# A change to a kernel

A Trainium2 kernel in Tile for eight cores. Each change is traced through the code before it is run; then its result is given, and at the end why.

## The inputs

From the reference program:

~~~python
D_MODEL = 2048
BATCH = 1
SEQ = 256
DEPTH = 1
MLA_HEADS = 8
Q_LORA = 512
KV_LORA = 512
QK_NOPE = 128
QK_ROPE = 64
V_DIM = 128
ROPE_THETA = 10000.0
Q_BLOCK = 128
DIL_HEADS = 8
DIL_DIM = 128
DIL_PATTERNS = ((128, 1), (512, 4), (2048, 16))
DIL_BLOCK = 64
N_BRANCH = 2
D_FF = -(-8 * D_MODEL // (3 * 256)) * 256
RMS_EPS = 1e-6
NEG_INF = -1e30
D_IN = Q_LORA + KV_LORA + QK_ROPE + 3 * DIL_HEADS * DIL_DIM + N_BRANCH * D_MODEL
kernel_name = "hybrid_mla_dilated_gated_encoder"
_drawn_inputs = setup_float32
def setup_float32(seed: int = 0) -> dict:
    key = jax.random.key(0)
    ks = jax.random.split(key, 22)
    def dense(k, fan_in, fan_out):
        return jax.random.normal(k, (DEPTH, fan_in, fan_out), jnp.float32) * fan_in ** -0.5
    def gain(k, n):
        return 1.0 + 0.05 * jax.random.normal(k, (DEPTH, n), jnp.float32)
    return {
        "x": jax.random.normal(ks[0], (BATCH, SEQ, D_MODEL), jnp.float32),
        "g_mix": gain(ks[1], D_MODEL),
        "w_in": dense(ks[2], D_MODEL, D_IN),
        "b_gate": 0.02 * jax.random.normal(ks[3], (DEPTH, N_BRANCH * D_MODEL), jnp.float32),
        "g_cq": gain(ks[4], Q_LORA),
        "w_uq": dense(ks[5], Q_LORA, MLA_HEADS * (QK_NOPE + QK_ROPE)),
        "g_ckv": gain(ks[6], KV_LORA),
        "w_ukv": dense(ks[7], KV_LORA, MLA_HEADS * (QK_NOPE + V_DIM)),
        "g_q_nope": gain(ks[8], QK_NOPE),
        "g_q_rope": gain(ks[9], QK_ROPE),
        "g_k_nope": gain(ks[10], QK_NOPE),
        "g_k_rope": gain(ks[11], QK_ROPE),
        "g_q_dil": gain(ks[12], DIL_DIM),
        "g_k_dil": gain(ks[13], DIL_DIM),
        "w_o_mla": dense(ks[14], MLA_HEADS * V_DIM, D_MODEL),
        "w_o_dil": dense(ks[15], DIL_HEADS * DIL_DIM, D_MODEL),
        "w_o": dense(ks[16], D_MODEL, D_MODEL),
        "g_ffn": gain(ks[17], D_MODEL),
        "w_gate_up": dense(ks[18], D_MODEL, 2 * D_FF),
        "w_down": dense(ks[19], D_FF, D_MODEL),
    }
def setup_float32(seed=0):
    import zlib
    import numpy as np
    out = dict(_drawn_inputs(seed))
    spreads = {}
    factors = {'g_mix': 3.71,
     'b_gate': 8.0,
     'g_cq': 8.0,
     'g_ckv': 8.0,
     'g_q_nope': 8.0,
     'g_q_rope': 8.0,
     'g_k_nope': 8.0,
     'g_k_rope': 8.0,
     'g_q_dil': 8.0,
     'g_k_dil': 8.0,
     'g_ffn': 7.393}
    for name, (base, spread) in spreads.items():
        noise = np.random.default_rng([zlib.crc32(name.encode()), seed]).standard_normal(out[name].shape)
        drawn = base * np.exp(spread * noise) if base else spread * noise
        out[name] = __import__('jax').numpy.asarray(drawn.astype(out[name].dtype))
    for name, factor in factors.items():
        out[name] = (out[name] * factor).astype(out[name].dtype)
    return out
def setup_inputs():
    return {k: jnp.asarray(v).astype(jnp.bfloat16) for k, v in setup_float32(0).items()}
~~~

## The kernel

This version passes the check below.

~~~python
import numpy as np
from concourse import mybir
import concourse.bass as bass
from concourse.libnrt import TRN2_NUM_CORES_PER_NODE
from concourse.replica_groups import get_cc_xor_peer_info
F32 = mybir.dt.float32
F16 = mybir.dt.float16
BF = mybir.dt.bfloat16
ACT = mybir.ActivationFunctionType
ALU = mybir.AluOpType
AX = mybir.AxisListType
EPS = 1e-6
CORES = ("core_a", "core_b", "hbm")
def input_shard_spec():
    col = (None, None, CORES)
    return {
        "w_uq": col,
        "w_ukv": col,
        "w_o_mla": col,
        "w_o_dil": col,
        "w_o": col,
        "w_down": col,
        "g_ffn": (None, CORES),
    }
def _consts():
    inv = (np.float32(10000.0) ** (-np.arange(0, 64, 2, dtype=np.float32) / np.float32(64))).astype(np.float32)
    ang = np.arange(256, dtype=np.float32)[:, None] * inv[None, :]
    cos, sin = np.cos(ang).astype(np.float32), np.sin(ang).astype(np.float32)
    rope = np.concatenate([cos, cos, -sin, sin], axis=1).reshape(2, 128, 128).transpose(1, 0, 2).reshape(128, 256)
    i = np.arange(256)
    d = np.abs(i[:, None] - i[None, :])
    cnt = (d <= 64).astype(np.float64) + (d % 4 == 0) + (d % 16 == 0)
    bias = np.stack([
        np.where(cnt > 0, -(2.0 ** -(h + 1)) * d + np.log(np.maximum(cnt, 1)), -1e30) for h in range(8)
    ]).astype(np.float32)
    return np.eye(128, dtype=np.float16), np.ascontiguousarray(rope), np.ascontiguousarray(bias)
def kernel(tc, ins, outs):
    with tc.manual_schedule(engines={mybir.EngineType.PE, mybir.EngineType.SP, mybir.EngineType.Activation, mybir.EngineType.DVE, mybir.EngineType.Pool}):
        _kernel(tc, ins, outs)
def _kernel(tc, ins, outs):
    nc = tc.nc
    out = outs[0]
    id_np, rope_np, bias_np = _consts()
    id_d = nc.inline_tensor(id_np, name="id_tab")
    rope_d = nc.inline_tensor(rope_np, name="rope_tab")
    bias_d = nc.inline_tensor(bias_np, name="bias_tab")
    PE, V, A, G = nc.tensor, nc.vector, nc.scalar, nc.gpsimd
    with tc.sbuf_pool(name="sb", bufs=1) as sb, tc.psum_pool(name="ps", bufs=1) as pp:
        def ps(bank, shape, dt=F32):
            return pp.tile(shape, dt, name=f"ps{bank}", tag=f"b{bank}")
        SYNC = mybir.DependencyInfo(mybir.DependencyClass.Sync, mybir.DependencyReason.DATA)
        id16 = sb.tile([128, 128], F16, name="id16")
        xt = sb.tile([128, 2, 2048], BF, name="xt", tag="wo")
        xv = ins["x"][0].rearrange("(b p) c -> p b c", p=128)
        nc.sync.dma_start(out=xt[:, 0, :], in_=xv[:, 0, :])
        A.dma_start(out=id16[:], in_=id_d[:, :])
        A.dma_start(out=xt[:, 1, :], in_=xv[:, 1, :])
        vec = sb.tile([16, 128], BF, name="vec")
        vec2 = sb.tile([18, 128], BF, name="vec2")
        rows = lambda n: ins[n][0].rearrange("(a b) -> a b", b=128)
        A.dma_start(out=vec[:], in_=rows("g_mix"))
        pid = nc.sync.partition_id()
        par = V.partition_id() % 2
        own, other = par * 128, (1 - par) * 128
        G.dma_start(out=vec2[0:4, :], in_=rows("g_cq"))
        G.dma_start(out=vec2[4:8, :], in_=rows("g_ckv"))
        for i, n in enumerate(("g_q_dil", "g_k_dil", "g_q_nope", "g_k_nope")):
            G.dma_start(out=vec2[8 + i:9 + i, :], in_=rows(n))
        G.dma_start(out=vec2[12:14, :], in_=rows("g_ffn"))
        grow = sb.tile([1, 128], BF, name="grow")
        G.dma_start(out=grow[:, 0:64], in_=ins["g_q_rope"][0:1, :])
        G.dma_start(out=grow[:, 64:128], in_=ins["g_k_rope"][0:1, :])
        win = ins["w_in"][0].rearrange("(k p) c -> p k c", p=128)
        wc = sb.tile([128, 16, 128], BF, name="wc", tag="wc")
        reg = sb.tile([128, 15360], BF, name="reg")
        wqk = reg[:, 0:4096].rearrange("p (k c) -> p k c", k=8)
        wv = reg[:, 4096:6144].rearrange("p (k c) -> p k c", k=8)
        wg = reg[:, 7168:15360].rearrange("p (k s c) -> p k s c", k=16, s=2)
        wkr = sb.tile([128, 16, 8], BF, name="wkr")
        wuq = sb.tile([128, 4, 192], BF, name="wuq")
        wukv = sb.tile([128, 4, 256], BF, name="wukv")
        bias = sb.tile([128, 2, 256], F32, name="bias", tag="bias")
        rope = sb.tile([128, 2, 128], F32, name="rope")
        wod = sb.tile([128, 8, 256], BF, name="wod")
        woa = sb.tile([128, 8, 256], BF, name="woa", tag="woa")
        xr = sb.tile([128, 2, 256], BF, name="xr")
        wgu0 = sb.tile([128, 16, 2, 320], BF, name="wgu0")
        wgu1 = reg[:, 0:12288].rearrange("p (k s c) -> p k s c", k=16, s=2)
        wdn = sb.tile([128, 8, 5, 256], BF, name="wdn")
        done = []
        W = 4
        def load(out, in_, after=None):
            d = nc.sync.dma_start(out=out, in_=in_)
            if len(done) >= W:
                tc.add_manual_dep(d.ins, done[-W].ins.name, SYNC, reason="queue depth")
            if after is not None:
                tc.add_manual_dep(d.ins, after.ins.name, SYNC, reason="queue order")
            done.append(d)
        def halves(n=2):
            return [slice(h * (16 // n), (h + 1) * (16 // n)) for h in range(n)]
        for ks in halves():
            load(wc[:, ks, :], win[:, ks, bass.ds(pid * 128, 128)])
        bg = ins["b_gate"][0].rearrange("(s c) -> s c", s=2)
        load(vec2[14:18, :], bg[:, bass.ds(pid * 256, 256)].rearrange("s (a b) -> s a b", b=128))
        def load_pair(dst, j, after=None):
            load(dst, win[:, bass.ds(pid % 2 * 8, 8), bass.ds(pid // 2 * 256 + (1088 + 1024 * j), 256)], after)
        def load_g(s):
            for ks in halves():
                load(wg[:, ks, s, :], win[:, ks, bass.ds(pid * 256 + (4160 + 2048 * s), 256)])
        for j in range(2):
            load_pair(wqk[:, :, j * 256:(j + 1) * 256], j)
        load(wkr[:], win[:, :, bass.ds(pid * 8 + 1024, 8)])
        load(wuq[:], ins["w_uq"][0].rearrange("(k p) c -> p k c", p=128))
        load(wukv[:], ins["w_ukv"][0].rearrange("(k p) c -> p k c", p=128))
        qkm = sb.tile([128, 4, 256], F16, name="qkm")
        epsc = sb.tile([128, 1], F32, name="epsc")
        ones = sb.tile([128, 128], F32, name="ones")
        onesb = sb.tile([128, 128], BF, name="onesb")
        warm = sb.tile([128, 512], BF, name="warm")
        V.memset(warm[:], 0.0)
        V.memset(epsc[:], EPS)
        V.memset(ones[:], 1.0)
        V.memset(onesb[:], 1.0)
        V.memset(qkm[:], 0.0)
        A.preload_act_table_set("natural_log_exp_and_others")
        idbf = sb.tile([128, 128], BF, name="idbf")
        call = sb.tile([128, 8, 128], F32, name="call")
        call16 = call[:].bitcast(F16)
        callb = call[:].bitcast(BF)
        cst = sb.tile([128, 8, 18], F32, name="cst")
        stall = sb.tile([128, 8, 2], F32, name="stall")
        oall = [sb.tile([128, 8, 256], BF, name=f"oall{i}") for i in range(2)]
        zall = [sb.tile([128, 8, 256], BF, name=f"zall{i}") for i in range(2)]
        h2 = sb.tile([128, 2, 8, 256], BF, name="h2")
        a5 = sb.tile([128, 8, 256], BF, name="a5")
        o2 = sb.tile([64, 8, 256], BF, name="o2")
        rqk = sb.tile([128, 2, 2, 128], F16, name="rqk")
        rv = sb.tile([128, 2, 128], F16, name="rv")
        h2all = [h2[:, i] for i in range(2)]
        aall = [oall[0][:], oall[1][:], zall[0][:], zall[1][:], callb, a5[0:64]]
        outall = [h2[:, i] for i in range(2)]
        stages = [call, cst, stall, *oall, *zall, h2, a5, o2, rqk, rv]
        with tc.collective(replica_groups=[list(range(8))], shared_outs=[d[:] for d in stages], sems=20) as cc:
            nsem = [0]
            def gather(dst, src):
                sem = cc.sems[nsem[0]]
                nsem[0] += 1
                inc = cc.remote_dma_broadcast_einops(dst, src, remote_sem=sem, repeat="R p f -> S p R f")
                cc.wait_inc(sem, inc, acquire=[dst])
            def swap(dst, src):
                sem = cc.sems[nsem[0]]
                nsem[0] += 1
                for arm in tc.SwitchCoreId([mybir.EngineType.Pool], n=TRN2_NUM_CORES_PER_NODE):
                    peer = get_cc_xor_peer_info(arm.logical, 1, node_id_4=arm.node_id_4)
                    cc.remote_dma(dst, src, remote_sem=sem, pid=peer.peer_pid, routing_id=peer.peer_routing_id, dma_engine_mask=peer.peer_dma_mask)
                cc.wait_inc(sem, 16, acquire=[dst])
            def keep_warm(bank, n):
                p = ps(bank, [128, 512])
                for _ in range(n):
                    PE.matmul(p[:], warm[:, 0:128], warm[:], start=True, stop=True)
            keep_warm(6, 10)
            hT = sb.tile([128, 16, 256], F16, name="hT")
            sx = sb.tile([128, 2, 2], F32, name="sx")
            rx = sb.tile([128, 2], F32, name="rx")
            dg = sb.tile([128, 2, 128], F16, name="dg")
            jka = sb.tile([128, 1024], BF, name="jka", tag="jka")
            jkv = sb.tile([128, 1152], BF, name="jkv", tag="jkv")
            def squares(tb, n):
                A.activation(jka[:, 0:n], xt[:, tb, 0:n], ACT.Square, accum_out=sx[:, tb, 0:1])
                V.scalar_tensor_tensor(jkv[:, 0:2048 - n], xt[:, tb, n:2048], 1.0, xt[:, tb, n:2048], ALU.mult, ALU.mult, accum_out=sx[:, tb, 1:2])
            def diag(tb):
                V.scalar_tensor_tensor(rx[:, tb:tb + 1], sx[:, tb, 0:1], 2048 * EPS, sx[:, tb, 1:2], ALU.add, ALU.add)
                A.activation(rx[:, tb:tb + 1], rx[:, tb:tb + 1], ACT.Ln, scale=1.0 / 2048)
                A.activation(rx[:, tb:tb + 1], rx[:, tb:tb + 1], ACT.Exp, scale=-0.5)
                A.mul(dg[:, tb, :], id16[:], rx[:, tb:tb + 1])
            def turn(tb, q, on_v):
                ts = slice(tb * 128, (tb + 1) * 128)
                p_x = ps(tb * 4 + q, [128, 4, 128])
                for j in range(4):
                    k = q * 4 + j
                    PE.matmul(p_x[:, j, :], xt[:, tb, k * 128:(k + 1) * 128], dg[:, tb, :], start=True, stop=True)
                if on_v:
                    V.tensor_tensor(hT[:, q * 4:q * 4 + 4, ts], p_x[:], gm[:, q * 4:q * 4 + 4].unsqueeze(2).broadcast_to([128, 4, 128]), ALU.mult)
                else:
                    for j in range(4):
                        k = q * 4 + j
                        A.mul(hT[:, k, ts], p_x[:, j, :], gm[:, k:k + 1])
            squares(0, 1024)
            diag(0)
            V.tensor_copy(idbf[:], id16[:])
            p_v = ps(7, [128, 16], BF)
            PE.transpose(p_v[:], vec[:], idbf[0:16, 0:16])
            gm = sb.tile([128, 16], F32, name="gm")
            squares(1, 960)
            V.tensor_copy(gm[:], p_v[:])
            diag(1)
            turn(0, 0, True)
            turn(0, 1, False)
            turn(0, 2, True)
            turn(0, 3, False)
            keep_warm(6, 4)
            turn(1, 0, True)
            turn(1, 1, False)
            turn(1, 2, True)
            turn(1, 3, True)
            def hsta(k, tb):
                return hT[:, k, tb * 128:(tb + 1) * 128]
            p_c = ps(0, [128, 256])
            for k in range(16):
                PE.matmul(p_c[:], wc[:, k, :], hT[:, k, :], start=k == 0, stop=k == 15)
            p_s = ps(1, [128, 18])
            p_v2 = ps(7, [128, 18], BF)
            PE.transpose(p_v2[:], vec2[:], idbf[0:18, 0:18])
            vT = sb.tile([128, 18], F32, name="vT")
            p_gr = ps(6, [128, 128])
            PE.matmul(p_gr[:], onesb[0:1, :], grow[:], start=True, stop=True)
            for tb in range(2):
                for k in range(16):
                    PE.matmul(p_s[:, 2 + 8 * tb:10 + 8 * tb], hsta(k, tb), wkr[:, k, :], start=k == 0, stop=k == 15)
            pay = sb.tile([128, 128], F32, name="pay")
            pay16 = pay[:].bitcast(F16)
            csq = sb.tile([128, 256], BF, name="csq")
            hown = sb.tile([128, 8, 256], F16, name="hown")
            V.tensor_copy(hown[:], hT[:, bass.ds(par * 8, 8), :])
            pay_i = V.tensor_copy(pay16, p_c[:])
            gather(call[:], pay[:])
            A.activation(csq[:], pay16, ACT.Square)
            for tb in range(2):
                PE.matmul(p_s[:, tb:tb + 1], csq[:, tb * 128:(tb + 1) * 128], onesb[:, 0:1], start=True, stop=True)
            pst = sb.tile([128, 18], F32, name="pst")
            pi = V.tensor_copy(pst[:], p_s[:])
            gather(cst[:], pst[:])
            V.tensor_copy(vT[:], p_v2[:])
            gr = sb.tile([128, 2, 64], F32, name="gr")
            A.copy(gr[:], p_gr[:].rearrange("p (a b) -> p a b", a=2))
            hb = sb.tile([128, 4], F32, name="hb")
            V.tensor_scalar(hb[:], vT[:, 14:18], 0.5, None, ALU.mult)
            gg = sb.tile([128, 2], F32, name="gg")
            V.tensor_tensor(gg[:], vT[:, 8:12:2], vT[:, 9:12:2], ALU.mult)
            wuq16 = sb.tile([128, 4, 192], F16, name="wuq16")
            wukv16 = sb.tile([128, 4, 256], F16, name="wukv16")
            def fold(k):
                V.tensor_scalar(wuq16[:, k, 0:64], wuq[:, k, 128:192], vT[:, k:k + 1], None, ALU.mult)
                V.tensor_scalar(wuq16[:, k, 64:192], wuq[:, k, 0:128], vT[:, k:k + 1], None, ALU.mult)
                V.tensor_scalar(wukv16[:, k, :], wukv[:, k, :], vT[:, 4 + k:5 + k], None, ALU.mult)
            fold(0)
            p_qk = [ps(2 + tb, [128, 2, 256]) for tb in range(2)]
            p_vd = ps(0, [128, 2, 256])
            pqk = sb.tile([128, 2, 2, 128], F16, name="pqk")
            pv_ = sb.tile([128, 2, 128], F16, name="pv_")
            def mm_qk(tb):
                for k in range(8):
                    PE.matmul(p_qk[tb][:], hown[:, k, tb * 128:(tb + 1) * 128], wqk[:, k, :].rearrange("p (j c) -> p j c", j=2), start=k == 0, stop=k == 7)
            mm_qk(0)
            for k in range(1, 4):
                fold(k)
            mm_qk(1)
            load(rope[:], rope_d[:, :].rearrange("p (b f) -> p b f", b=2), pay_i)
            load_pair(wv[:], 2, pi)
            load_g(0)
            load(bias[:], bias_d[bass.ds(pid, 1), :, :].rearrange("o (b p) f -> p (o b) f", p=128))
            load_g(1)
            load(wod[:], ins["w_o_dil"][0].rearrange("(k p) c -> p k c", p=128))
            load(woa[:], ins["w_o_mla"][0].rearrange("(k p) c -> p k c", p=128))
            ropeg = sb.tile([128, 4, 128], F32, name="ropeg")
            for i in range(2):
                for lo, hi, g0 in ((0, 64, 0), (64, 96, 32), (96, 128, 0)):
                    G.tensor_tensor(ropeg[:, 2 * i:2 * i + 2, lo:hi], rope[:, :, lo:hi], gr[:, i:i + 1, g0:g0 + hi - lo].broadcast_to([128, 2, hi - lo]), ALU.mult)
            p_m = [ps(4 + tb, [128, 448]) for tb in range(2)]
            for tb in range(2):
                for k in range(4):
                    PE.matmul(p_m[tb][:, 0:192], call16[:, k, tb * 128:(tb + 1) * 128], wuq16[:, k, :], start=k == 0, stop=k == 3)
                for k in range(4):
                    PE.matmul(p_m[tb][:, 192:448], call16[:, 4 + k, tb * 128:(tb + 1) * 128], wukv16[:, k, :], start=k == 0, stop=k == 3)
            for tb in range(2):
                for k in range(8):
                    PE.matmul(p_vd[:, tb, :], hown[:, k, tb * 128:(tb + 1) * 128], wv[:, k, :], start=k == 0, stop=k == 7)
            ms = sb.tile([128, 10], F32, name="ms")
            rm = sb.tile([128, 10], F32, name="rm")
            rn = sb.tile([128, 4, 64], F32, name="rn")
            t1 = sb.tile([128, 4, 64], F32, name="ro1")
            t2 = sb.tile([128, 4, 64], F32, name="ro2")
            vm = sb.tile([128, 2, 128], BF, name="vm")
            sqr = sb.tile([128, 2, 64], F32, name="sqr")
            mc = sb.tile([128, 2, 2], F32, name="mc")
            sqm = sb.tile([128, 2, 320], F32, name="sqm", tag="jka")
            kr = cst[:, :, 2:18].rearrange("p r (b j) -> p b r j", b=2)
            def rope_mix(i):
                ii = slice(i, i + 2)
                V.tensor_tensor(t1[:, ii], rn[:, ii], ropeg[:, ii, 0:64], ALU.mult)
                V.tensor_tensor(t2[:, ii, 0:32], rn[:, ii, 32:64], ropeg[:, ii, 64:96], ALU.mult)
                V.tensor_tensor(t2[:, ii, 32:64], rn[:, ii, 0:32], ropeg[:, ii, 96:128], ALU.mult)
                V.tensor_tensor(qkm[:, ii, 128:192], t1[:, ii], t2[:, ii], ALU.add)
            for tb in range(2):
                A.activation(sqr[:, tb, :].rearrange("p (r j) -> p r j", r=8), kr[:, tb], ACT.Square, scale=64.0 ** -0.5)
            V.tensor_reduce(mc[:], cst[:, :, 0:2].rearrange("p (g r) b -> p g b r", g=2), AX.X, ALU.add)
            V.tensor_reduce(ms[:, 8:10], sqr[:], AX.X, ALU.add)
            A.activation(rm[:, 8:10], ms[:, 8:10], ACT.Ln, bias=epsc[:])
            A.activation(rm[:, 8:10], rm[:, 8:10], ACT.Exp, scale=-0.5)
            mc2 = sb.tile([128, 2, 2], F32, name="mc2")
            V.tensor_scalar(mc2[:], mc[:], 1.0 / 512, EPS, ALU.mult, ALU.add)
            eq = sb.tile([128, 2, 3], F32, name="eq")
            for i, g in enumerate((1, 0, 0)):
                V.tensor_scalar(eq[:, :, i], mc2[:, g, :], EPS, None, ALU.mult)
            V.tensor_copy(ms[:, 6:8], mc2[:, 1, :])
            def m_squares(tb):
                A.activation(sqm[:, tb, 64:320], p_m[tb][:, 64:320], ACT.Square, scale=128.0 ** -0.5)
                A.activation(sqm[:, tb, 0:64], p_m[tb][:, 0:64], ACT.Square, scale=64.0 ** -0.5)
            def m_sums(tb):
                V.tensor_reduce(ms[:, 3 * tb + 1:3 * tb + 3], sqm[:, tb, 64:320].rearrange("p (a b) -> p a b", a=2), AX.X, ALU.add)
                V.tensor_reduce(ms[:, 3 * tb:3 * tb + 1], sqm[:, tb, 0:64], AX.X, ALU.add)
            for tb in range(2):
                V.tensor_copy(pqk[:, tb], p_qk[tb][:, :, bass.ds(other, 128)])
            swap(rqk[:], pqk[:])
            gpid = G.partition_id()
            G.tensor_copy(xr[:], xt[:, :, bass.ds(gpid * 256, 256)])
            m_squares(0)
            for tb in range(2):
                V.tensor_scalar(rn[:, 2 + tb, :].rearrange("p (r j) -> p r j", r=8), kr[:, tb], rm[:, 8 + tb:9 + tb], None, ALU.mult)
            rope_mix(2)
            m_sums(0)
            m_squares(1)
            qkd = sb.tile([128, 2, 2, 128], F16, name="qkd")
            kd = sb.tile([128, 2, 128], F16, name="kd")
            vd = sb.tile([128, 2, 128], BF, name="vd")
            md = sb.tile([128, 2, 2], F32, name="md")
            rd = sb.tile([128, 2, 2], F32, name="rd")
            sqd = sb.tile([128, 2, 2, 128], F32, name="sqd", tag="wc")
            rqs = sb.tile([128, 2], F32, name="rqs")
            for tb in range(2):
                V.tensor_tensor(qkd[:, tb], p_qk[tb][:, :, bass.ds(own, 128)], rqk[:, tb], ALU.add)
            V.tensor_copy(pv_[:], p_vd[:, :, bass.ds(other, 128)])
            swap(rv[:], pv_[:])
            for j in (1, 0):
                for tb in range(2):
                    A.activation(sqd[:, tb, j, :], qkd[:, tb, j, :], ACT.Square, scale=128.0 ** -0.5, accum_out=md[:, j, tb:tb + 1])
            A.activation(rd[:], md[:], ACT.Ln, bias=epsc[:])
            A.activation(rd[:], rd[:], ACT.Exp, scale=-0.5)
            m_sums(1)
            msv = ms[:, 0:6].rearrange("p (b i) -> p b i", b=2)
            V.tensor_tensor(msv[:, :, 0:2], msv[:, :, 0:2], eq[:, :, 1:3], ALU.add)
            V.tensor_tensor(ms[:, 2:6:3], ms[:, 2:6:3], eq[:, :, 0], ALU.add)
            A.activation(rm[:, 0:8], ms[:, 0:8], ACT.Ln)
            A.activation(rm[:, 0:8], rm[:, 0:8], ACT.Exp, scale=-0.5)
            for tb in range(2):
                V.tensor_scalar(kd[:, tb, :], qkd[:, tb, 1, :], rd[:, 1, tb:tb + 1], None, ALU.mult)
            V.tensor_scalar(rqs[:], rd[:, 0, :], 128.0 ** -0.5, None, ALU.mult)
            V.tensor_scalar(qkm[:, 0, 0:128], p_m[0][:, 64:192], rm[:, 1:2], None, ALU.mult)
            A.mul(qkm[:, 1, 0:128], p_m[1][:, 64:192], rm[:, 4:5])
            for tb in range(2):
                V.tensor_scalar(rn[:, tb, :], p_m[tb][:, 0:64], rm[:, 3 * tb:3 * tb + 1], None, ALU.mult)
            for tb in range(2):
                A.mul(qkm[:, 2 + tb, 0:128], p_m[tb][:, 192:320], rm[:, 2 + 3 * tb:3 + 3 * tb])
            rope_mix(0)
            for tb in range(2):
                A.mul(vm[:, tb, :], p_m[tb][:, 320:448], rm[:, 6 + tb:7 + tb])
            gt = sb.tile([128, 2, 2, 256], F32, name="gt")
            gorder = [(0, 0), (0, 1), (1, 0), (1, 1)]
            p_gt = {}
            def gate(i, lo, hi):
                s, ct = gorder[i]
                if lo == 0:
                    p_gt[i] = ps((1, 0, 2)[i], [128, 256])
                for k in range(lo, hi):
                    PE.matmul(p_gt[i][:], wg[:, k, s, ct * 128:(ct + 1) * 128], hT[:, k, :], start=k == 0, stop=k == 15)
            def gate_out(i, func):
                s, ct = gorder[i]
                A.activation(gt[:, s, ct, :], p_gt[i][:], func, scale=0.5, bias=hb[:, 2 * s + ct:2 * s + ct + 1])
            p_mt = [ps(7, [128, 2, 256], F16), ps(6, [128, 2, 256], F16)]
            def mtr(i, h):
                for tb in range(2):
                    PE.transpose(p_mt[h][:, i, tb * 128:(tb + 1) * 128], qkm[:, 2 * i + tb, h * 128:(h + 1) * 128], id16[:])
            mT = sb.tile([128, 2, 2, 256], F16, name="mT")
            prm = sb.tile([128, 2, 256], F16, name="prm")
            prd = sb.tile([128, 2, 256], F16, name="prd")
            td = sb.tile([128, 2, 256], F32, name="td", tag="jkv")
            sm = sb.tile([128, 4, 4], F32, name="sm")
            scm = 192.0 ** -0.5
            gate(0, 0, 8)
            p_dt = ps(2, [128, 2, 256], F16)
            for tb in range(2):
                PE.transpose(p_dt[:, 0, tb * 128:(tb + 1) * 128], qkd[:, tb, 0, :], id16[:])
            for tb in range(2):
                PE.transpose(p_dt[:, 1, tb * 128:(tb + 1) * 128], kd[:, tb, :], id16[:])
            dT = sb.tile([128, 2, 256], F16, name="dT")
            V.tensor_scalar(dT[:, 0, :], p_dt[:, 0, :], gg[:, 0:1], None, ALU.mult)
            V.tensor_copy(dT[:, 1, :], p_dt[:, 1, :])
            V.tensor_tensor(vd[:], p_vd[:, :, bass.ds(own, 128)], rv[:], ALU.add)
            gate(0, 8, 16)
            p_sd = ps(3, [128, 2, 256])
            for qb in range(2):
                PE.matmul(p_sd[:, qb, :], dT[:, 0, qb * 128:(qb + 1) * 128], dT[:, 1, :], start=True, stop=True)
            mtr(0, 0)
            mtr(1, 0)
            mtr(0, 1)
            mtr(1, 1)
            A.mul(mT[:, 0, 0, :], p_mt[0][:, 0, :], gg[:, 1:2])
            A.copy(mT[:, 0, 1, :], p_mt[0][:, 1, :])
            for qb in range(2):
                V.scalar_tensor_tensor(td[:, qb, :], p_sd[:, qb, :], rqs[:, qb:qb + 1], bias[:, qb, :], ALU.mult, ALU.add)
                V.tensor_reduce(sm[:, 1, 2 + qb:3 + qb], td[:, qb, :], AX.X, ALU.max, negate=True)
                if qb == 0:
                    V.tensor_copy(mT[:, 1, :, :], p_mt[1][:])
                A.activation(prd[:, qb, :], td[:, qb, :], ACT.Exp, bias=sm[:, 1, 2 + qb:3 + qb], accum_out=sm[:, 2, 2 + qb:3 + qb])
            gate(1, 0, 8)
            p_ms = [ps(4 + qb, [128, 256]) for qb in range(2)]
            for qb in range(2):
                for h in range(2):
                    PE.matmul(p_ms[qb][:], mT[:, h, 0, qb * 128:(qb + 1) * 128], mT[:, h, 1, :], start=h == 0, stop=h == 1)
            V.reciprocal(sm[:, 3, 2:4], sm[:, 2, 2:4])
            for qb in range(2):
                V.tensor_scalar(prd[:, qb, :], prd[:, qb, :], sm[:, 3, 2 + qb:3 + qb], None, ALU.mult)
            for qb in range(2):
                V.tensor_reduce(sm[:, 0, qb:qb + 1], p_ms[qb][:], AX.X, ALU.max)
                V.tensor_scalar(sm[:, 1, qb:qb + 1], sm[:, 0, qb:qb + 1], -scm, None, ALU.mult)
                A.activation(prm[:, qb, :], p_ms[qb][:], ACT.Exp, bias=sm[:, 1, qb:qb + 1], scale=scm, accum_out=sm[:, 2, qb:qb + 1])
            def ptr(pr, banks, name, eng):
                pT = sb.tile([128, 2, 256], F16, name=f"pT_{name}")
                for kb in range(2):
                    p_pt = ps(banks[kb], [128, 256], F16)
                    for qb in range(2):
                        PE.transpose(p_pt[:, qb * 128:(qb + 1) * 128], pr[:, qb, kb * 128:(kb + 1) * 128], id16[:])
                    if eng == "a":
                        A.copy(pT[:, kb, :], p_pt[:])
                    else:
                        V.tensor_copy(pT[:, kb, :], p_pt[:])
                return pT
            def pv(pT, v, bank, dst, eng):
                p_o = ps(bank, [128, 256])
                for kb in range(2):
                    PE.matmul(p_o[:], v[:, kb, :], pT[:, kb, :], start=kb == 0, stop=kb == 1)
                return A.copy(dst, p_o[:]) if eng == "a" else V.tensor_copy(dst, p_o[:])
            oa = sb.tile([128, 256], BF, name="oa")
            ob = sb.tile([128, 256], BF, name="ob")
            gate(1, 8, 12)
            pTd = ptr(prd, (3, 7), "d", "v")
            gate(1, 12, 16)
            obi = pv(pTd, vd, 6, ob[:], "a")
            gather(oall[1][:], ob[:])
            V.reciprocal(sm[:, 3, 0:2], sm[:, 2, 0:2])
            for qb in range(2):
                V.tensor_scalar(prm[:, qb, :], prm[:, qb, :], sm[:, 3, qb:qb + 1], None, ALU.mult)
            A.preload_act_table_set("exp_and_others")
            gate(2, 0, 8)
            pTm = ptr(prm, (4, 5), "m", "v")
            gate(2, 8, 12)
            oai = pv(pTm, vm, 7, oa[:], "v")
            gather(oall[0][:], oa[:])
            gate_out(0, ACT.Tanh)
            gate_out(1, ACT.Tanh)
            gate(2, 12, 16)
            gate_out(2, ACT.Tanh)
            p_xr = ps(3, [128, 2, 256], BF)
            for ct in range(2):
                for tb in range(2):
                    PE.transpose(p_xr[:, ct, tb * 128:(tb + 1) * 128], xr[:, tb, ct * 128:(ct + 1) * 128], idbf[:])
            xT = sb.tile([128, 2, 256], F32, name="xT")
            A.copy(xT[:], p_xr[:])
            wo = sb.tile([128, 16, 256], BF, name="wo", tag="wo")
            wo_d = ins["w_o"][0].rearrange("(k p) c -> p k c", p=128)
            for ks in halves():
                load(wo[:, ks, :], wo_d[:, ks, :])
            wgu_d = ins["w_gate_up"][0].rearrange("(k p) c -> p k c", p=128)
            CH = [slice(4 * c, 4 * c + 4) for c in range(4)]
            def load_gu0(c, after):
                for s in range(2):
                    load(wgu0[:, CH[c], s, :], wgu_d[:, CH[c], bass.ds(pid * 704 + 5632 * s, 320)], after)
            def load_gu1(c, after):
                for s in range(2):
                    load(wgu1[:, CH[c], s, :], wgu_d[:, CH[c], bass.ds(pid * 704 + (320 + 5632 * s), 384)], after)
            T = [slice(0, 128), slice(128, 256)]
            xTg = sb.tile([128, 2, 256], F32, name="xTg")
            gfh = sb.tile([128, 2], F32, name="gfh")
            V.tensor_scalar(gfh[:], vT[:, 12:14], 0.5, None, ALU.mult)
            for ct in range(2):
                V.tensor_scalar(xTg[:, ct, :], xT[:, ct, :], vT[:, 12 + ct:13 + ct], None, ALU.mult)
            zi = {}
            def gate3(tb):
                p = ps(tb, [128, 256])
                for k in range(16):
                    PE.matmul(p[:, T[tb]], wg[:, k, 1, 128:256], hT[:, k, T[tb]], start=k == 0, stop=k == 15)
                A.activation(gt[:, 1, 1, T[tb]], p[:, T[tb]], ACT.Tanh, scale=0.5, bias=hb[:, 3:4])
            def y_z(tb):
                zz = {}
                for s in (1, 0):
                    w = (woa, wod)[s]
                    p = ps(4 + 2 * s + tb, [128, 2, 128])
                    for ct in range(2):
                        for h in range(8):
                            PE.matmul(p[:, ct, :], w[:, h, ct * 128:(ct + 1) * 128], oall[s][:, h, T[tb]], start=h == 0, stop=h == 7)
                    zz[s] = sb.tile([128, 2, 128], F32, name=f"zz{s}{tb}", tag="tmp", bufs=6)
                    V.scalar_tensor_tensor(zz[s][:], gt[:, s, :, T[tb]], 1.0, p[:], ALU.add, ALU.mult)
                z = sb.tile([128, 2, 128], BF, name=f"z{tb}")
                zi[tb] = V.tensor_tensor(z[:], zz[0][:], zz[1][:], ALU.add)
                gather(zall[tb][:], z[:].rearrange("p c t -> p (c t)"))
            load_gu0(0, None)
            load_gu0(1, obi)
            load_gu0(2, oai)
            gate3(0)
            y_z(0)
            load_gu0(3, zi[0])
            gate3(1)
            y_z(1)
            x1 = sb.tile([128, 2, 256], F32, name="x1", tag="bias")
            x1q = sb.tile([128, 2, 256], BF, name="x1q", tag="jkv")
            p_st = ps(1, [128, 2])
            p_w = [ps(2 + tb, [128, 2, 128]) for tb in range(2)]
            hgi = {}
            def w_o(tb):
                for ct in range(2):
                    for k in range(16):
                        PE.matmul(p_w[tb][:, ct, :], wo[:, k, ct * 128:(ct + 1) * 128], zall[tb][:, k // 2, T[k % 2]], start=k == 0, stop=k == 15)
                hg = sb.tile([128, 2, 128], BF, name=f"hg{tb}")
                for ct in range(2):
                    hgi[tb] = V.scalar_tensor_tensor(hg[:, ct, :], p_w[tb][:, ct, :], gfh[:, ct:ct + 1], xTg[:, ct, T[tb]], ALU.mult, ALU.add)
                gather(h2all[tb], hg[:].rearrange("p c t -> p (c t)"))
            w_o(0)
            load_gu1(0, zi[1])
            load_gu1(1, hgi[0])
            w_o(1)
            load_gu1(2, hgi[1])
            load_gu1(3, hgi[1])
            for tb in range(2):
                V.scalar_tensor_tensor(x1[:, :, T[tb]], p_w[tb][:], 0.5, xT[:, :, T[tb]], ALU.mult, ALU.add)
                A.activation(x1q[:, :, T[tb]], x1[:, :, T[tb]], ACT.Square)
            st = sb.tile([128, 2], F32, name="st")
            def stats():
                for tb in range(2):
                    for ct in range(2):
                        PE.matmul(p_st[:, tb:tb + 1], x1q[:, ct, T[tb]], onesb[:, 0:1], start=ct == 0, stop=ct == 1)
                V.tensor_copy(st[:], p_st[:])
                gather(stall[:], st[:])
            def gu_mm(p, w, c, tb=None):
                for k in range(4 * c, 4 * c + 4):
                    if tb is None:
                        PE.matmul(p[:].rearrange("p (b t) -> p b t", b=2), w(k), h2[:, :, k // 2, T[k % 2]], start=k == 0, stop=k == 15)
                    else:
                        PE.matmul(p[:, T[tb]], w(k), h2[:, tb, k // 2, T[k % 2]], start=k == 0 and tb == 0, stop=False)
            def w0(i, s):
                return lambda k: wgu0[:, k, s, i * 128:(i + 1) * 128]
            def w1(i, s):
                return lambda k: wgu1[:, k, s, i * 128:(i + 1) * 128]
            pt = [ps(b, [128, 256]) for b in (4, 5, 6, 7)]
            def first(c, tb=None):
                for j in (0, 2, 1, 3):
                    gu_mm(pt[j], w0(j // 2, j % 2), c, tb)
            first(0, 0)
            first(1, 0)
            stats()
            first(0, 1)
            first(1, 1)
            first(2)
            first(3)
            ss = sb.tile([128, 2], F32, name="ss")
            V.tensor_reduce(ss[:], stall[:].rearrange("p r b -> p b r"), AX.X, ALU.add)
            ss2 = sb.tile([128, 2], F32, name="ss2")
            V.tensor_scalar(ss2[:], ss[:], 1.0 / 2048, EPS, ALU.mult, ALU.add)
            rs = sb.tile([128, 2], F32, name="rs")
            seed = sb.tile([128, 2], mybir.dt.int32, name="seed")
            y2 = sb.tile([128, 2], F32, name="y2")
            V.tensor_scalar(seed[:], ss2[:].bitcast(mybir.dt.int32), 1, None, ALU.arith_shift_right)
            V.tensor_scalar(rs[:].bitcast(mybir.dt.int32), seed[:], -1, 0x5F3759DF, ALU.mult, ALU.add)
            for _ in range(4):
                V.tensor_tensor(y2[:], rs[:], rs[:], ALU.mult)
                V.scalar_tensor_tensor(y2[:], ss2[:], -0.5, y2[:], ALU.mult, ALU.mult)
                V.scalar_tensor_tensor(rs[:], y2[:], 1.5, rs[:], ALU.add, ALU.mult)
            rb = sb.tile([128, 2, 2, 128], BF, name="rb")
            for tb in range(2):
                V.tensor_scalar(rb[:, 0, tb, :], ones[:], rs[:, tb:tb + 1], None, ALU.mult)
                V.scalar_tensor_tensor(rb[:, 1, tb, :], ones[:], rs[:, tb:tb + 1], rb[:, 0, tb, :], ALU.mult, ALU.subtract)
            wdn2 = sb.tile([128, 4, 256], BF, name="wdn2", tag="wc")
            wgu5 = sb.tile([128, 16, 128], BF, name="wgu5", tag="woa")
            for h in range(4):
                for s in range(2):
                    G.tensor_copy(wgu5[:, h * 4:(h + 1) * 4, s * 64:(s + 1) * 64], wgu0[:, h * 4:(h + 1) * 4, s, 256:320])
            FF = [0, 128, 320, 448, 576]
            wdn_d = ins["w_down"][0].rearrange("(r f) c -> f r c", r=8)
            for i in (0, 1, 5, 2, 3, 4):
                if i < 5:
                    load(wdn[:, :, i, :], wdn_d[FF[i]:FF[i] + 128])
                else:
                    for e in range(2):
                        load(wdn2[64 * e:64 * e + 64], wdn_d[256:320, e::2])
            def act_piece(i, gp, up, n):
                vv = sb.tile([128, 256], F32, name=f"vv{i}", tag="tmp", bufs=6)
                th = sb.tile([128, 256], F32, name=f"th{i}", tag="tmp", bufs=6)
                uu = sb.tile([128, 256], F32, name=f"uu{i}", tag="tmp", bufs=6)
                ac = sb.tile([n, 256], BF, name=f"ac{i}")
                V.tensor_tensor(vv[0:n, :], gp, R[0:n, :], ALU.mult)
                A.activation(th[0:n, :], vv[0:n, :], ACT.Tanh, scale=0.5)
                V.tensor_tensor(uu[0:n, :], up, R[0:n, :] if n == 128 else R[64:128, :], ALU.mult)
                V.scalar_tensor_tensor(th[0:n, :], th[0:n, :], 1.0, vv[0:n, :], ALU.add, ALU.mult)
                V.tensor_tensor(ac[:], th[0:n, :], uu[0:n, :], ALU.mult)
                gather(aall[i], ac[:])
            pm = ps(3, [128, 256])
            for c in range(4):
                gu_mm(pm, lambda k: wgu5[:, k, :], c)
            p_R = ps(1, [128, 256])
            for tb in range(2):
                for j in range(2):
                    PE.matmul(p_R[:, tb * 128:(tb + 1) * 128], rb[:, j, tb, :], idbf[:], start=j == 0, stop=j == 1)
            R = sb.tile([128, 256], F32, name="R")
            A.copy(R[:], p_R[:])
            for i in range(2):
                act_piece(i, pt[2 * i][:], pt[2 * i + 1][:], 128)
            act_piece(5, pm[0:64, :], pm[64:128, :], 64)
            pt = [ps(b, [128, 256]) for b in (0, 1, 2, 4, 5, 6)]
            for c in range(4):
                for j in range(6):
                    gu_mm(pt[j], w1(j // 2, j % 2), c)
            for i in range(3):
                act_piece(2 + i, pt[2 * i][:], pt[2 * i + 1][:], 128)
            G.tensor_copy(a5[64:128, 0::2, :], a5[0:64, 1::2, :])
            SEG = [(0, 128), (128, 64), (192, 64)]
            DB = [(7, 3), (0, 1), (2, 4)]
            p_d = {}
            def down(g, pieces):
                t0, n = SEG[g]
                for i in pieces:
                    w, a = (wdn[:, :, i, :], aall[i]) if i < 5 else (wdn2[:], a5[:, 0::2, :])
                    for ct in range(2):
                        if i == 0:
                            p_d[g, ct] = ps(DB[g][ct], [128, n])
                        last = 4 if i == 5 else 8
                        for r in range(last):
                            PE.matmul(p_d[g, ct][:], w[:, r, ct * 128:(ct + 1) * 128], a[:, r, t0:t0 + n], start=i == 0 and r == 0, stop=i == 4 and r == 7)
            foT = {}
            def add_x(g):
                t0, n = SEG[g]
                foT[g] = sb.tile([128, 2, n], BF, name=f"foT{g}")
                for ct in range(2):
                    V.scalar_tensor_tensor(foT[g][:, ct, :], p_d[g, ct][:], 0.5, x1[:, ct, t0:t0 + n], ALU.mult, ALU.add)
            def emit(g, dst, parts):
                t0, n = SEG[g]
                p = ps((5, 6, 5)[g], [n, 256], BF)
                for ct in range(2):
                    PE.transpose(p[:, ct * 128:(ct + 1) * 128], foT[g][:, ct, :], idbf[:])
                fo = sb.tile([n, 256], BF, name=f"fo{g}")
                V.tensor_copy(fo[:], p[:])
                gather(dst, fo[:])
                m = n // parts
                for i in range(parts):
                    (nc.sync if i % 2 == 0 else A).dma_start(out=out[0, t0 + i * m:t0 + (i + 1) * m, :], in_=dst[i * m:(i + 1) * m].rearrange("p r f -> p (r f)"))
            for g in range(3):
                down(g, (0, 1))
            for g in range(3):
                down(g, (5,))
            down(0, (2,))
            down(1, (2,))
            down(0, (3, 4))
            add_x(0)
            down(1, (3,))
            emit(0, h2[:, 0], 1)
            down(1, (4,))
            add_x(1)
            down(2, (2,))
            emit(1, h2[0:64, 1], 1)
            down(2, (3, 4))
            add_x(2)
            emit(2, o2[:], 2)
~~~

## The check

Each version is built for the chip and then run in the instruction-level simulator with its race detector on. The run must end, and the outputs must be finite and agree with the reference within bounds. A version can fail by a data race, a semaphore race, a deadlock, NaN or inf, wrong values, a read of memory that it has not written, or a refusal by the build. The simulator fills memory that was never written with NaN and refuses most reads of bytes that still belong to an earlier tile. Tile gives a tile its slot at its first write; tiles of one tag take their slots in the order in which the code first writes them, while other ready work may be reordered; a deadlock over slots is found when the kernel is built. The race detector takes semaphore waits and drains, with what follows from them, as order. Queue order serves between TensorE's matmuls and transposes, except in the row-tile case below; on another engine it does not order a compute instruction's write after an earlier compute instruction's read, whatever the distance. It also counts as data races, when nothing orders them, two engines on one PSUM bank and 32-partition quadrant, reads included; two matmuls from different row tiles of one tiling mode into one bank and quadrant; and two Pool instructions in which different Q7 cores both read or both write the same 16 partitions, the cores being counted from each operand's start partition. A wait on an engine's compute instruction covers its earlier compute instructions. Most reads of SBUF or PSUM bytes last written under another tensor's name are refused, padding included.

## Change 1, to the kernel above

~~~diff
--- before.py
+++ after.py
@@ -104,9 +104,8 @@
         load(vec2[14:18, :], bg[:, bass.ds(pid * 256, 256)].rearrange("s (a b) -> s a b", b=128))
         def load_pair(dst, j, after=None):
             load(dst, win[:, bass.ds(pid % 2 * 8, 8), bass.ds(pid // 2 * 256 + (1088 + 1024 * j), 256)], after)
-        def load_g(s):
-            for ks in halves():
-                load(wg[:, ks, s, :], win[:, ks, bass.ds(pid * 256 + (4160 + 2048 * s), 256)])
+        def load_g(s, h, after=None):
+            load(wg[:, halves()[h], s, :], win[:, halves()[h], bass.ds(pid * 256 + (4160 + 2048 * s), 256)], after)
         for j in range(2):
             load_pair(wqk[:, :, j * 256:(j + 1) * 256], j)
         load(wkr[:], win[:, :, bass.ds(pid * 8 + 1024, 8)])
@@ -257,11 +256,7 @@
             mm_qk(1)
             load(rope[:], rope_d[:, :].rearrange("p (b f) -> p b f", b=2), pay_i)
             load_pair(wv[:], 2, pi)
-            load_g(0)
-            load(bias[:], bias_d[bass.ds(pid, 1), :, :].rearrange("o (b p) f -> p (o b) f", p=128))
-            load_g(1)
-            load(wod[:], ins["w_o_dil"][0].rearrange("(k p) c -> p k c", p=128))
-            load(woa[:], ins["w_o_mla"][0].rearrange("(k p) c -> p k c", p=128))
+            load_g(0, 0)
             ropeg = sb.tile([128, 4, 128], F32, name="ropeg")
             for i in range(2):
                 for lo, hi, g0 in ((0, 64, 0), (64, 96, 32), (96, 128, 0)):
@@ -310,8 +305,14 @@
                 V.tensor_reduce(ms[:, 3 * tb + 1:3 * tb + 3], sqm[:, tb, 64:320].rearrange("p (a b) -> p a b", a=2), AX.X, ALU.add)
                 V.tensor_reduce(ms[:, 3 * tb:3 * tb + 1], sqm[:, tb, 0:64], AX.X, ALU.add)
             for tb in range(2):
-                V.tensor_copy(pqk[:, tb], p_qk[tb][:, :, bass.ds(other, 128)])
+                pqi = V.tensor_copy(pqk[:, tb], p_qk[tb][:, :, bass.ds(other, 128)])
             swap(rqk[:], pqk[:])
+            load_g(0, 1, pqi)
+            load(bias[:], bias_d[bass.ds(pid, 1), :, :].rearrange("o (b p) f -> p (o b) f", p=128))
+            load_g(1, 0)
+            load_g(1, 1)
+            load(wod[:], ins["w_o_dil"][0].rearrange("(k p) c -> p k c", p=128))
+            load(woa[:], ins["w_o_mla"][0].rearrange("(k p) c -> p k c", p=128))
             gpid = G.partition_id()
             G.tensor_copy(xr[:], xt[:, :, bass.ds(gpid * 256, 256)])
             m_squares(0)
@@ -320,6 +321,12 @@
             rope_mix(2)
             m_sums(0)
             m_squares(1)
+            m_sums(1)
+            msv = ms[:, 0:6].rearrange("p (b i) -> p b i", b=2)
+            V.tensor_tensor(msv[:, :, 0:2], msv[:, :, 0:2], eq[:, :, 1:3], ALU.add)
+            V.tensor_tensor(ms[:, 2:6:3], ms[:, 2:6:3], eq[:, :, 0], ALU.add)
+            A.activation(rm[:, 0:8], ms[:, 0:8], ACT.Ln)
+            A.activation(rm[:, 0:8], rm[:, 0:8], ACT.Exp, scale=-0.5)
             qkd = sb.tile([128, 2, 2, 128], F16, name="qkd")
             kd = sb.tile([128, 2, 128], F16, name="kd")
             vd = sb.tile([128, 2, 128], BF, name="vd")
@@ -327,33 +334,28 @@
             rd = sb.tile([128, 2, 2], F32, name="rd")
             sqd = sb.tile([128, 2, 2, 128], F32, name="sqd", tag="wc")
             rqs = sb.tile([128, 2], F32, name="rqs")
+            def d_stats(j):
+                for tb in range(2):
+                    A.activation(sqd[:, tb, j, :], qkd[:, tb, j, :], ACT.Square, scale=128.0 ** -0.5, accum_out=md[:, j, tb:tb + 1])
+                A.activation(rd[:, j, :], md[:, j, :], ACT.Ln, bias=epsc[:])
+                A.activation(rd[:, j, :], rd[:, j, :], ACT.Exp, scale=-0.5)
             for tb in range(2):
                 V.tensor_tensor(qkd[:, tb], p_qk[tb][:, :, bass.ds(own, 128)], rqk[:, tb], ALU.add)
+            d_stats(1)
+            V.tensor_scalar(qkm[:, 0, 0:128], p_m[0][:, 64:192], rm[:, 1:2], None, ALU.mult)
+            A.mul(qkm[:, 1, 0:128], p_m[1][:, 64:192], rm[:, 4:5])
+            for tb in range(2):
+                V.tensor_scalar(rn[:, tb, :], p_m[tb][:, 0:64], rm[:, 3 * tb:3 * tb + 1], None, ALU.mult)
+            for tb in range(2):
+                A.mul(qkm[:, 2 + tb, 0:128], p_m[tb][:, 192:320], rm[:, 2 + 3 * tb:3 + 3 * tb])
+            for tb in range(2):
+                V.tensor_scalar(kd[:, tb, :], qkd[:, tb, 1, :], rd[:, 1, tb:tb + 1], None, ALU.mult)
             V.tensor_copy(pv_[:], p_vd[:, :, bass.ds(other, 128)])
             swap(rv[:], pv_[:])
-            for j in (1, 0):
-                for tb in range(2):
-                    A.activation(sqd[:, tb, j, :], qkd[:, tb, j, :], ACT.Square, scale=128.0 ** -0.5, accum_out=md[:, j, tb:tb + 1])
-            A.activation(rd[:], md[:], ACT.Ln, bias=epsc[:])
-            A.activation(rd[:], rd[:], ACT.Exp, scale=-0.5)
-            m_sums(1)
-            msv = ms[:, 0:6].rearrange("p (b i) -> p b i", b=2)
-            V.tensor_tensor(msv[:, :, 0:2], msv[:, :, 0:2], eq[:, :, 1:3], ALU.add)
-            V.tensor_tensor(ms[:, 2:6:3], ms[:, 2:6:3], eq[:, :, 0], ALU.add)
-            A.activation(rm[:, 0:8], ms[:, 0:8], ACT.Ln)
-            A.activation(rm[:, 0:8], rm[:, 0:8], ACT.Exp, scale=-0.5)
-            for tb in range(2):
-                V.tensor_scalar(kd[:, tb, :], qkd[:, tb, 1, :], rd[:, 1, tb:tb + 1], None, ALU.mult)
-            V.tensor_scalar(rqs[:], rd[:, 0, :], 128.0 ** -0.5, None, ALU.mult)
-            V.tensor_scalar(qkm[:, 0, 0:128], p_m[0][:, 64:192], rm[:, 1:2], None, ALU.mult)
-            A.mul(qkm[:, 1, 0:128], p_m[1][:, 64:192], rm[:, 4:5])
-            for tb in range(2):
-                V.tensor_scalar(rn[:, tb, :], p_m[tb][:, 0:64], rm[:, 3 * tb:3 * tb + 1], None, ALU.mult)
-            for tb in range(2):
-                A.mul(qkm[:, 2 + tb, 0:128], p_m[tb][:, 192:320], rm[:, 2 + 3 * tb:3 + 3 * tb])
             rope_mix(0)
             for tb in range(2):
                 A.mul(vm[:, tb, :], p_m[tb][:, 320:448], rm[:, 6 + tb:7 + tb])
+            d_stats(0)
             gt = sb.tile([128, 2, 2, 256], F32, name="gt")
             gorder = [(0, 0), (0, 1), (1, 0), (1, 1)]
             p_gt = {}
@@ -385,15 +387,15 @@
             dT = sb.tile([128, 2, 256], F16, name="dT")
             V.tensor_scalar(dT[:, 0, :], p_dt[:, 0, :], gg[:, 0:1], None, ALU.mult)
             V.tensor_copy(dT[:, 1, :], p_dt[:, 1, :])
-            V.tensor_tensor(vd[:], p_vd[:, :, bass.ds(own, 128)], rv[:], ALU.add)
+            V.tensor_scalar(rqs[:], rd[:, 0, :], 128.0 ** -0.5, None, ALU.mult)
             gate(0, 8, 16)
-            p_sd = ps(3, [128, 2, 256])
-            for qb in range(2):
-                PE.matmul(p_sd[:, qb, :], dT[:, 0, qb * 128:(qb + 1) * 128], dT[:, 1, :], start=True, stop=True)
             mtr(0, 0)
             mtr(1, 0)
             mtr(0, 1)
             mtr(1, 1)
+            p_sd = ps(3, [128, 2, 256])
+            for qb in range(2):
+                PE.matmul(p_sd[:, qb, :], dT[:, 0, qb * 128:(qb + 1) * 128], dT[:, 1, :], start=True, stop=True)
             A.mul(mT[:, 0, 0, :], p_mt[0][:, 0, :], gg[:, 1:2])
             A.copy(mT[:, 0, 1, :], p_mt[0][:, 1, :])
             for qb in range(2):
@@ -407,13 +409,16 @@
             for qb in range(2):
                 for h in range(2):
                     PE.matmul(p_ms[qb][:], mT[:, h, 0, qb * 128:(qb + 1) * 128], mT[:, h, 1, :], start=h == 0, stop=h == 1)
+            def m_softmax(qb):
+                V.tensor_reduce(sm[:, 0, qb:qb + 1], p_ms[qb][:], AX.X, ALU.max)
+                V.tensor_scalar(sm[:, 1, qb:qb + 1], sm[:, 0, qb:qb + 1], -scm, None, ALU.mult)
+                A.activation(prm[:, qb, :], p_ms[qb][:], ACT.Exp, bias=sm[:, 1, qb:qb + 1], scale=scm, accum_out=sm[:, 2, qb:qb + 1])
+            m_softmax(0)
             V.reciprocal(sm[:, 3, 2:4], sm[:, 2, 2:4])
             for qb in range(2):
                 V.tensor_scalar(prd[:, qb, :], prd[:, qb, :], sm[:, 3, 2 + qb:3 + qb], None, ALU.mult)
-            for qb in range(2):
-                V.tensor_reduce(sm[:, 0, qb:qb + 1], p_ms[qb][:], AX.X, ALU.max)
-                V.tensor_scalar(sm[:, 1, qb:qb + 1], sm[:, 0, qb:qb + 1], -scm, None, ALU.mult)
-                A.activation(prm[:, qb, :], p_ms[qb][:], ACT.Exp, bias=sm[:, 1, qb:qb + 1], scale=scm, accum_out=sm[:, 2, qb:qb + 1])
+            m_softmax(1)
+            V.tensor_tensor(vd[:], p_vd[:, :, bass.ds(own, 128)], rv[:], ALU.add)
             def ptr(pr, banks, name, eng):
                 pT = sb.tile([128, 2, 256], F16, name=f"pT_{name}")
                 for kb in range(2):
@@ -432,16 +437,16 @@
                 return A.copy(dst, p_o[:]) if eng == "a" else V.tensor_copy(dst, p_o[:])
             oa = sb.tile([128, 256], BF, name="oa")
             ob = sb.tile([128, 256], BF, name="ob")
-            gate(1, 8, 12)
+            gate(1, 8, 16)
+            gate(2, 0, 4)
             pTd = ptr(prd, (3, 7), "d", "v")
-            gate(1, 12, 16)
+            gate(2, 4, 8)
             obi = pv(pTd, vd, 6, ob[:], "a")
             gather(oall[1][:], ob[:])
             V.reciprocal(sm[:, 3, 0:2], sm[:, 2, 0:2])
             for qb in range(2):
                 V.tensor_scalar(prm[:, qb, :], prm[:, qb, :], sm[:, 3, qb:qb + 1], None, ALU.mult)
             A.preload_act_table_set("exp_and_others")
-            gate(2, 0, 8)
             pTm = ptr(prm, (4, 5), "m", "v")
             gate(2, 8, 12)
             oai = pv(pTm, vm, 7, oa[:], "v")
@@ -493,8 +498,8 @@
                 z = sb.tile([128, 2, 128], BF, name=f"z{tb}")
                 zi[tb] = V.tensor_tensor(z[:], zz[0][:], zz[1][:], ALU.add)
                 gather(zall[tb][:], z[:].rearrange("p c t -> p (c t)"))
-            load_gu0(0, None)
-            load_gu0(1, obi)
+            load_gu0(0, obi)
+            load_gu0(1, oai)
             load_gu0(2, oai)
             gate3(0)
             y_z(0)
~~~

### Trace

1. The diff, in order.
 - `load_g` becomes `load_g(s, h, after=None)`: one half of `wg[:, :, s, :]` per call.
 - The loads after `load_pair(wv[:], 2, pi)` shrink to `load_g(0, 0)`; the rest move after `swap(rqk[:], pqk[:])`, the first of them gated on `pqi`.
 - `m_sums(1)`, the `msv` adds and the Ln/Exp over `rm[:, 0:8]` move ahead of `qkd`.
 - `d_stats(j)` splits the `rd` computation by j. `d_stats(1)` comes early and `d_stats(0)` after `vm`; the `qkm`, `rn` and `kd` work moves ahead of `pv_` and its swap.
 - In the `dT` area `vd` (reads bank 0, `p_vd`) goes out and `rqs` comes in; the `mtr` calls go ahead of `p_sd` (bank 3).
 - `m_softmax(qb)` is split around the `prd` scaling; `vd` is placed after `m_softmax(1)`.
 - Gate pieces: `gate(1, 8, 16)`, `gate(2, 0, 4)`, `ptr`, `gate(2, 4, 8)`; bank 2 opens earlier.
 - `load_gu0(0, obi)`, `load_gu0(1, oai)`.

2. Loads. Does every half of `wg` still arrive? The calls are (0,0), (0,1), (1,0) and (1,1); `halves()[0]` is 0:8 and `halves()[1]` is 8:16, so all of `wg` is written. `wod`, `woa` and `bias` keep one load each. `gate(0, 0, 8)` reads k 0..7 of s=0 and `gate(0, 8, 16)` reads the second half; both loads stand earlier in the code. The SP queue stops at `pqi`, a Vector copy whose only data input is `p_qk`, and `mm_qk` reads `wqk`, loaded far earlier; the Vector work ahead of `pqi` needs no load that stands behind it on SP. No cycle arises through SP here.

3. `rm`, `ms`, `eq`. `m_sums(1)` reads `sqm[:, 1]`, written by `m_squares(1)` just above. `msv` columns 0:6 are filled by `m_sums(0)` and `m_sums(1)`; columns 6:8 by `V.tensor_copy(ms[:, 6:8], mc2[:, 1, :])`. `eq` is written before. The Ln over 0:8 then has every input. The earlier use of `rm[:, 8:10]` is a disjoint column range. Closed.

4. `d_stats`. With j=1, `md[:, 1, 0:2]` is written by the two accumulations and read by the Ln into `rd[:, 1, :]`; `kd` reads `rd[:, 1, tb]` after that. With j=0, `rd[:, 0, :]` is written after `vm`, and `rqs` reads it in the `dT` area, ahead of the `td` loop that uses `rqs`. All writes precede reads. `sqd` on tag `wc` follows the reads of `wc` by `p_c`. Closed by these lines.

5. Semaphores. The swaps stay in order: `rqk`, then `rv`, each taking the next `cc.sems` entry, and the gathers after them keep theirs. `pv_` reads `p_vd` half `other` only, before the swap. The number of transfers is unchanged. Nothing shared arises.

6. `mtr` ahead of `p_sd`. `mtr(i, h)` writes `p_mt` in banks 7 and 6 from `qkm`; `qkm` needs Vector and Scalar work issued earlier. `p_sd` in bank 3 follows `p_qk[1]`, whose last reader is the `qkd` add. `mT[:, 1]` is copied in the qb=0 trip, after the `td` reduction. No later PE work feeds these. Closed.

7. Now `vd`. The line is `V.tensor_tensor(vd[:], p_vd[:, :, bass.ds(own, 128)], rv[:], ALU.add)`, and `p_vd = ps(0, [128, 2, 256])`: tag `b0`, one slot. Which tile comes next in bank 0? `gate` takes `ps((1, 0, 2)[i], ...)` when `lo == 0`. For i=0 that is bank 1, for i=1 bank 0, for i=2 bank 2. So the first matmul of `gate(1, 0, 8)` is the first write of the next `b0` tile.

8. Where does `gate(1, 0, 8)` stand? It is untouched by the diff: directly after the `prd` loop and before `p_ms`. In the old code `vd` stood before `gate(0, 8, 16)`, so every reader of `p_vd` preceded that write. In the new code the order is `gate(1, 0, 8)`, the `p_ms` matmuls, `m_softmax(0)`, the `prd` scaling, `m_softmax(1)`, then `vd`. The last read of `p_vd` now follows the first write of its successor on a one-slot tag.

9. Can the write go ahead of the read? The slot of `p_vd` is released only after all its accessors, and `vd` is one. So the first matmul of `gate(1, 0, 8)` waits for `vd` on the Vector engine.

10. Can `vd` run while PE waits? Its data inputs are `p_vd` and `rv`, and neither needs PE any more. Its place in the Vector stream is after `V.tensor_reduce(sm[:, 0, qb:qb + 1], p_ms[qb][:], ...)` for qb 0 and 1. Those need `p_ms`, whose four matmuls stand after `gate(1, 0, 8)` in the PE stream.
 The cycle is: `gate(1, 0, 8)` k=0 → `vd` → `m_softmax(0)` reduce → `p_ms[0]` matmul → `gate(1, 0, 8)`.

11. Could reordering of ready work break it? `kernel` wraps everything in `tc.manual_schedule(engines={PE, SP, Activation, DVE, Pool})`, which names both PE and DVE, so their instructions keep the written order. PE cannot pass the blocked gate to reach `p_ms`, and Vector cannot pull `vd` in front of the reduction. If the scheduler were free on either engine, the cycle would dissolve; that is the only escape, and the wrapper speaks against it.

12. Could the clash end as a data race or as a read of another tile's bytes? Either would need the bank handed to `p_gt[1]` with `vd` still outstanding. The release depends on every accessor, so the slot is not handed over and the wait comes first.

13. The remaining gates. `gate(2, 0, 4)` opens bank 2 after `p_dt`, whose readers are the two `dT` writes on Vector, issued earlier; k pieces 0:4, 4:8, 8:12 and 12:16 cover 16 with start at 0 and stop at 15. `gate(1, 8, 16)` completes bank 0. `ptr(prd, (3, 7), ...)` uses banks of `p_sd` and `p_mt[0]`, both read before. These are sound by themselves.

14. `load_gu0(0, obi)` and `load_gu0(1, oai)`: `obi` and `oai` are defined before, and neither depends on a `wgu0` load. Closed.

15. Weighing. Only the moved `vd` fails, and it does so on every schedule that keeps PE and Vector in written order: a slot cycle over bank 0, expected to be found at the build before any value is computed. The residual doubt is whether the manual schedule leaves room to hoist `vd`. The forecast is a deadlock.

Verdict before the run: it deadlocks (chance of passing: 5 in 100).

### Result

The version deadlocked.

~~~text
concourse.bass_interp.DeadlockException: Deadlock detected!
Tile ps0_819 (needed by I-820, InstMatmult from kernel.py::367) is waiting for a slot of tag 'b0' of pool 'ps' (bufs=1); all of that tag's slots are held by ps0_350.
If the tiles on a line above must be live at the same time, raise bufs= for their tag or give some of them another tag.
Core 0, ins I-821, InstMatmult from kernel.py::367 deadlocked waiting for instruction I-820, InstMatmult from kernel.py::367 to start in instruction I-821
Core 0, ins I-822, InstMatmult from kernel.py::367 deadlocked waiting for instruction I-821, InstMatmult from kernel.py::367 to start in instruction I-822
Core 0, ins I-830, InstMatmult from kernel.py::411 deadlocked waiting for instruction I-827, InstMatmult from kernel.py::367 to start in instruction I-830
Core 0, ins I-831, InstMatmult from kernel.py::411 deadlocked waiting for instruction I-830, InstMatmult from kernel.py::411 to start in instruction I-831
Core 0, ins I-832, InstMatmult from kernel.py::411 deadlocked waiting for instruction I-831, InstMatmult from kernels/tile_own_d
~~~

## Trying a fix

Steps 7 to 10 found it: `ps0_350` is `p_vd`, `ps0_819` is `p_gt[1]`, I-820 to I-827 are `gate(1, 0, 8)`, and I-830 starts `p_ms`. The last message line is cut. `vd` must precede both that gate and `m_softmax(0)`; this place still defers it past `td`.

~~~diff
--- before.py
+++ after.py
@@ -405,4 +405,5 @@
                     V.tensor_copy(mT[:, 1, :, :], p_mt[1][:])
                 A.activation(prd[:, qb, :], td[:, qb, :], ACT.Exp, bias=sm[:, 1, 2 + qb:3 + qb], accum_out=sm[:, 2, 2 + qb:3 + qb])
+            V.tensor_tensor(vd[:], p_vd[:, :, bass.ds(own, 128)], rv[:], ALU.add)
             gate(1, 0, 8)
             p_ms = [ps(4 + qb, [128, 256]) for qb in range(2)]
@@ -419,5 +420,4 @@
                 V.tensor_scalar(prd[:, qb, :], prd[:, qb, :], sm[:, 3, 2 + qb:3 + qb], None, ALU.mult)
             m_softmax(1)
-            V.tensor_tensor(vd[:], p_vd[:, :, bass.ds(own, 128)], rv[:], ALU.add)
             def ptr(pr, banks, name, eng):
                 pT = sb.tile([128, 2, 256], F16, name=f"pT_{name}")
~~~

`vd` then waits only for `p_vd`, `rv` and Vector work fed by PE instructions ahead of the gate, so bank 0 is released before `p_ms` is needed. Its reader `pv` comes later. Banks 1 to 7 keep all reads ahead of their next tile's first write, and the gate pieces still cover k 0 to 15. No tile or semaphore is added. The remaining risk is a race or cycle from the other moves that the build deadlock hid. Chance of passing: 92 in 100.

The patched version passed the check.

The patched version passed, so no second fault was hidden; it was not run on a chip. The patch cures the cycle. It gives up part of the deferral: Vector waits for `rv` ahead of `m_softmax(0)`. The cause's "must precede both that gate and `m_softmax(0)`" is too strong: by the traced ring, standing ahead of `m_softmax(0)` in the Vector order is enough, though that was not run.

## Why change 1 failed

The deciding rule is Tile's, and the message shows it at work: a one-slot tag hands over its slot only when the earlier tile's accessors are done. Under the written engine orders, such an accessor may not queue behind work that needs the new tile's first write or anything queued behind that write. Before the change, `vd` stood ahead of both softmax reductions on Vector, so it needed nothing from behind the gate.

On a chip. The build stops while the instructions are being ordered, so no program exists and nothing reaches a chip.

The trace in hindsight. The forecast was right, and by the real cause. Steps 7 to 10 decided it and hold.

Step 11 rested on a reading of `tc.manual_schedule` that no printed line spells out; the result agrees with it, since the blocked matmuls wait on one another in written order. Step 12's doubt, a race or a foreign read instead, is settled: the slot was never handed over. Step 15's doubt about hoisting `vd` is settled too. The loads, statistics and other gates closed in steps 2 to 6, 13 and 14 stay in the patched version, which passed. The trace named no second fault, and the run showed none.

To carry over. When a read of a PSUM tile is moved later under a fixed engine order, find the next tile of the same one-slot tag and check that nothing queued ahead of the moved read needs that tile's first write or work queued behind it.
